# A change to a kernel

A Trainium2 kernel in raw Bass. Each change is traced through the code before it is run; then its result is given, and at the end why.

## The inputs

From the reference program:

~~~python
D_MODEL = 1024
BATCH = 1
SEQ = 1024
DEPTH = 1
DEC_BATCH = 1
DEC_SEQ = 512
PAST_LEN = 128
D_FF = 2816
N_HEADS_A = 8
N_KV_A = 2
HEAD_DIM_A = 64
GROUP_A = N_HEADS_A // N_KV_A
WINDOW = 128
BLOCK = 128
N_HEADS_B = 8
Q_LORA = 256
KV_LORA = 128
NOPE_B = 64
ROPE_B = 32
QK_DIM_B = NOPE_B + ROPE_B
V_DIM_B = 64
ROPE_THETA = 10000.0
EPS = 1e-6
A_Q = N_HEADS_A * HEAD_DIM_A
A_KV = N_KV_A * HEAD_DIM_A
IN_WIDTH = A_Q + 2 * A_KV + Q_LORA + KV_LORA + ROPE_B
MIX_WIDTH = N_HEADS_A * HEAD_DIM_A + N_HEADS_B * V_DIM_B
N_MOD = 9
kernel_name = "hymba_swa_mla_macaron_adaln_encoder"
_drawn_inputs = setup_inputs
def setup_inputs(seed: int = 0) -> dict:
    key = jax.random.key(seed)
    ks = jax.random.split(key, 32)
    f32 = jnp.float32
    def nrm(k, shape, std):
        return jax.random.normal(k, shape, f32) * std
    def gain(k, dim):
        return 1.0 + 0.02 * jax.random.normal(k, (DEPTH, dim), f32)
    L = DEPTH
    return {
        "x_prompt": nrm(ks[0], (BATCH, SEQ, D_MODEL), 1.0),
        "x_sample": nrm(ks[1], (DEC_BATCH, DEC_SEQ, D_MODEL), 1.0),
        "c_prompt": nrm(ks[2], (BATCH, D_MODEL), 1.0),
        "c_sample": nrm(ks[3], (DEC_BATCH, D_MODEL), 1.0),
        "ada_w": nrm(ks[4], (L, D_MODEL, N_MOD * D_MODEL), D_MODEL ** -0.5),
        "ada_b": nrm(ks[5], (L, N_MOD * D_MODEL), 0.02),
        "ffn1_norm": gain(ks[6], D_MODEL),
        "ffn1_wg": nrm(ks[7], (L, D_MODEL, D_FF), D_MODEL ** -0.5),
        "ffn1_wu": nrm(ks[8], (L, D_MODEL, D_FF), D_MODEL ** -0.5),
        "ffn1_wd": nrm(ks[9], (L, D_FF, D_MODEL), D_FF ** -0.5),
        "mix_norm": gain(ks[10], D_MODEL),
        "w_in": nrm(ks[11], (L, D_MODEL, IN_WIDTH), D_MODEL ** -0.5),
        "swa_q_norm": gain(ks[12], HEAD_DIM_A),
        "swa_k_norm": gain(ks[13], HEAD_DIM_A),
        "swa_sink": nrm(ks[14], (L, N_HEADS_A), 0.5),
        "mla_q_lora_norm": gain(ks[15], Q_LORA),
        "mla_w_uq": nrm(ks[16], (L, Q_LORA, N_HEADS_B * QK_DIM_B), Q_LORA ** -0.5),
        "mla_kv_lora_norm": gain(ks[17], KV_LORA),
        "mla_w_ukv": nrm(ks[18], (L, KV_LORA, N_HEADS_B * (NOPE_B + V_DIM_B)), KV_LORA ** -0.5),
        "mla_q_norm": gain(ks[19], QK_DIM_B),
        "mla_k_norm": gain(ks[20], QK_DIM_B),
        "w_out": nrm(ks[21], (L, MIX_WIDTH, D_MODEL), MIX_WIDTH ** -0.5),
        "ffn2_norm": gain(ks[22], D_MODEL),
        "ffn2_wg": nrm(ks[23], (L, D_MODEL, D_FF), D_MODEL ** -0.5),
        "ffn2_wu": nrm(ks[24], (L, D_MODEL, D_FF), D_MODEL ** -0.5),
        "ffn2_wd": nrm(ks[25], (L, D_FF, D_MODEL), D_FF ** -0.5),
        "final_norm": gain(ks[26], D_MODEL),
    }
def setup_inputs(seed=0):
    import zlib
    import numpy as np
    out = dict(_drawn_inputs(seed))
    spreads = {}
    factors = {'ffn1_norm': 6.682,
     'mix_norm': 8.0,
     'swa_q_norm': 8.0,
     'swa_k_norm': 8.0,
     'swa_sink': 8.0,
     'mla_q_lora_norm': 8.0,
     'mla_kv_lora_norm': 8.0,
     'mla_q_norm': 8.0,
     'mla_k_norm': 8.0,
     'ffn2_norm': 7.522,
     'final_norm': 2.823}
    for name, (base, spread) in spreads.items():
        noise = np.random.default_rng([zlib.crc32(name.encode()), seed]).standard_normal(out[name].shape)
        drawn = base * np.exp(spread * noise) if base else spread * noise
        out[name] = __import__('jax').numpy.asarray(drawn.astype(out[name].dtype))
    for name, factor in factors.items():
        out[name] = (out[name] * factor).astype(out[name].dtype)
    return out
~~~

## The kernel

This version passes the check below. Parts that the changes do not touch are left out, as marked.

~~~python
from contextlib import ExitStack
import concourse.bass as bass
import numpy as np
from concourse import mybir
F32 = mybir.dt.float32
F32R = mybir.dt.float32r
BF16 = mybir.dt.bfloat16
ALU = mybir.AluOpType
ACT = mybir.ActivationFunctionType
AX_X = mybir.AxisListType.X
P = 128
D = 1024
KD = D // P
S_PROMPT, S_SAMPLE = 1024, 512
TOK = S_PROMPT + S_SAMPLE
CH = 512
NCH = TOK // CH
NT = TOK // P
TPC = CH // P
F = 2816
FT = F // P
N_MOD = 9
NJ = N_MOD * KD
# ... lines 24 to 26 left out
QKB = NOPE + ROPE
QL, KVL = 256, 128
W_IN = HA * DA + 2 * KVA * DA + QL + KVL + ROPE
SH1, SC1, G1, SH2, SC2, G2, SH3, SC3, G3 = range(N_MOD)
ROW_G = NJ
ROW_QL = ROW_G + 3 * KD
ROW_KVL = ROW_QL + QL // P
ROW_QN = ROW_KVL + 1
ROW_KN = ROW_QN + 1
# ... lines 36 to 41 stand in the diff
            return ctx.enter_context(nc.semaphore(name))
        def sb(scope, name, shape, dt=F32):
            return scope.enter_context(nc.sbuf_tensor(name, shape, dt))
        PS = ctx.enter_context(nc.psum_tensor("PS", [P, 8, 512], F32))
        ident = sb(ctx, "ident", [P, P])
        ones = sb(ctx, "ones", [P, P])
# ... lines 48 to 79 stand in the diff
        x_out = sb(s4, "x_out", [P, 2, KD, P])
        y_sb = sb(s4, "y_sb", [P, 2, D])
        y_sq = sb(s4, "y_sq", [P, D])
        fgain = sb(s4, "fgain", [P, D])
        s4.close()
        sW.close()
        sA = ExitStack()
        q_ring = sb(sA, "q_ring", [P, QR, 2, CH], F32R)
        k_hi = sb(sA, "k_hi", [P, 2 * S_PROMPT], F32R)
        k_lo = sb(sA, "k_lo", [P, 2 * S_PROMPT], F32R)
        vv = sb(sA, "vv", [P, 2, S_PROMPT // P, 2, VB + 2])
# ... lines 91 to 161 left out
        row_plan = [(io["ada_b"].rearrange("a (r m) -> (a r) m", m=P), 0, NJ, P),
                    (io["ffn1_norm"].rearrange("a (r m) -> (a r) m", m=P), ROW_G, KD, P),
                    (io["mix_norm"].rearrange("a (r m) -> (a r) m", m=P), ROW_G + KD, KD, P),
                    (io["ffn2_norm"].rearrange("a (r m) -> (a r) m", m=P), ROW_G + 2 * KD, KD, P),
                    (io["mla_q_lora_norm"].rearrange("a (r m) -> (a r) m", m=P), ROW_QL, QL // P, P),
                    (io["mla_kv_lora_norm"], ROW_KVL, 1, P),
                    (io["mla_q_norm"][:, 0:NOPE], ROW_QN, 1, NOPE),
                    (io["mla_k_norm"][:, 0:NOPE], ROW_KN, 1, NOPE),
                    (io["c_prompt"].rearrange("a (r m) -> (a r) m", m=P), ROW_C, KD, P),
                    (io["c_sample"].rearrange("a (r m) -> (a r) m", m=P), ROW_C + KD, KD, P)]
        rows_landed = sem("rows_landed")
        consts_landed = sem("consts_landed")
        consts_set = sem("consts_set")
# ... lines 175 to 186 stand in the diff
        sq_used = sem("sq_used")
        root_ready = sem("root_ready")
        rstd_ready = sem("rstd_ready")
        xn_ready = sem("xn_ready")
        hi_ready = sem("hi_ready")
        h_ready = sem("h_ready")
        raw_landed = [sem(f"raw_landed{i}") for i in range(2)]
        w_hi_ready = sem("w_hi_ready")
        w_ready = sem("w_ready")
        ffn_steps = sem("ffn_steps")
        silu_done = sem("silu_done")
        prod_done = sem("prod_done")
        hid_hi_done = sem("hid_hi_done")
        hid_ready = sem("hid_ready")
        acc_done = sem("acc_done")
# ... lines 202 to 214 left out
        def start_counts(eng, owner):
            for s in Steps.made:
                if s.owner == owner:
                    eng.sem_inc(s.sem, 4 * len(s.steps))
# ... lines 219 to 262 left out
        block = ctx.enter_context(nc.Block())
        RS, WS, DS = 2, 3, 2
        NPAIR = FT // 2
        UNITS = 6
        PER_FFN = NPAIR * UNITS
        STEPS = NCH * 4 + NCH * KD
        def gu_step(f, it, n, c):
            return it * STEPS + (f * NPAIR * STEPS + STEPS + n * NCH + c + 1)
        def down_step(f, it, i):
# ... lines 272 to 282 stand in the diff
                        src = (wg, wu)[n % 2][:, :, bass.ds((it * 2 + n // 2) * P, P)]
                        dst = raw[:, n % RS, :].rearrange("p (k m) -> p k m", k=KD)
                    else:
# ... lines 286 to 326 stand in the diff
                        for t in range(2):
                            w = slice(m * P, (m + 1) * P)
                            col = slice(c * CH, (c + 1) * CH)
# ... lines 330 to 482 stand in the diff
                dve.memset(eps_col[:, i:i + 1], EPS * n)
# ... lines 484 to 510 stand in the diff
            for i in range(N_MW):
                if i >= RS:
                    sp.wait_ge(mw_ready, i - RS + 1)
                src, n = mix_pieces[i][0], mix_pieces[i][1]
                sp.dma_start(raw[:, i % RS, 0:n], src).then_inc(mw_landed[i % RS], 16)
        def mix_weight_hi(act):
            act.wait_ge(ffn_steps, gu_step(0, NPAIR - 1, 3, NCH - 1))
            for i in range(N_MW):
                _, n, hi, lo = mix_pieces[i]
                act.wait_ge(mw_landed[i % RS], 16 * (i // RS + 1))
                act.activation(hi, raw[:, i % RS, 0:n], ACT.Copy).then_inc(mw_hi_ready, 1)
        def mix_weight_lo(pool):
            for i in range(N_MW):
                _, n, hi, lo = mix_pieces[i]
                pool.wait_ge(mw_hi_ready, i + 1)
                pool.tensor_tensor(lo, raw[:, i % RS, 0:n], hi.bitcast(F32), ALU.subtract).then_inc(mw_ready, 1)
# ... lines 527 to 540 left out
        def pe_latent(pe, u):
            pe.wait_ge(vZ.sem, vZ.at(u, "ckv"))
            pe.wait_ge(aN.sem, aN.at(min(u + 1, NT - 1) if isinstance(u, int) else u + 1, "root"))
# ... lines 544 to 583 left out
        def act_n1(act, u):
            act.wait_ge(gN.sem, gN.at(u - 1, "h_lo"))
            act.activation(xs[:, :, :], XT[:, :, tok(u)], ACT.Square).then_inc(*aN.tick("square"))
# ... lines 587 to 591 left out
        def act_n3(act, u):
            act.wait_ge(vN.sem, vN.at(u, "h"))
            act.wait_ge(pZ.sem, pZ.at(u - 1, "z"))
            act.activation(ht_hi[:, :, :], hn[:, :, :], ACT.Copy).then_inc(*aN.tick("h_hi"))
# ... lines 596 to 604 left out
        def act_z2(act, u):
# ... lines 606 to 620 left out
            act.activation(krr[:, bass.ds(u, 1), :], kr_r[:, :].unsqueeze(1), ACT.Copy).then_inc(*aZ.tick("kr_kept"))
# ... lines 622 to 628 left out
        def act_m(act, u):
# ... lines 630 to 634 left out
            act.activation(s2_, PS[:, 6:8, 0:384], ACT.Square).then_inc(*aM.tick("q_copied"))
# ... lines 636 to 638 left out
            act.activation(vb_sb[:, :, 0:VB], kv[:, :, NOPE:NOPE + VB], ACT.Copy).then_inc(*aM.tick("v_copied"))
            act.wait_ge(vM.sem, vM.at(u, "q_sum"))
            act.activation(m_sq[:, :, 0:NOPE], kv[:, :, 0:NOPE], ACT.Square).then_inc(*aM.tick("k_square"))
            act.activation(st[:, 16:24], st[:, 16:24], ACT.Sqrt, bias=eps_col[:, 2:3]).then_inc(*aM.tick("q_root"))
# ... lines 643 to 645 left out
        def act_t(act, u):
            act.wait_ge(pT_.sem, pT_.at(u, "qT"))
            act.wait_ge(mq_written, (u - 1) * 32 + 64)
            act.activation(qT_st[:, 0, :, :].rearrange("p (b h) t -> p b (h t)", b=2), PS[0:QKB, 4:6, :], ACT.Copy,
                           scale=par[0:QKB, ROW_QN:ROW_QN + 1]).then_inc(*aT.tick("qT"))
            act.wait_ge(pT_.sem, pT_.at(u, "kT"))
            act.wait_ge(mk_written, (u - 1) * 32 + 64)
            act.activation(kT_st[:, 0, :, :].rearrange("p (b h) t -> p b (h t)", b=2), PS[0:QKB, 6:8, :], ACT.Copy,
                           scale=par[0:QKB, ROW_KN:ROW_KN + 1]).then_inc(*aT.tick("kT"))
# ... lines 655 to 662 left out
            dve.wait_ge(vN.sem, vN.at(u, "rstd"))
# ... lines 664 to 870 left out
        for first, n in seqs:
# ... lines 872 to 876 left out
        for seq, (first, n) in enumerate(seqs):
# ... lines 878 to 1036 left out
        def act_turn(act, un):
            if un.u in turn_no:
                act.wait_ge(o_turned, turn_no[un.u] + 1)
                dst, src = o_place(H_hi, un)
# ... lines 1041 to 1106 left out
        def dve_turn(dve, un):
            if un.u in turn_no:
                dve.wait_ge(o_hi_done, turn_no[un.u] + 1)
                dst, src = o_place(H_lo, un)
# ... lines 1111 to 1149 left out
        def attention_loads(sp):
# ... lines 1151 to 1178 left out
            def load_k(seq, head):
                first, n = seqs[seq]
# ... lines 1181 to 1190 left out
            def load_v(seq, pair):
                first, n = seqs[seq]
# ... lines 1193 to 1228 left out
        def wo_split_hi(act):
            act.wait_ge(o_turned, len(turns_out))
            with act.Fori(0, KD // 2) as it:
                for n in range(2):
                    act.wait_ge(wo_landed[n], it * 16 + 16)
                    act.wait_ge(wo_done, it * 6 + (3 * n + 3))
                    act.activation(W_hi[:, n, :], raw[:, n, :], ACT.Copy).then_inc(wo_hi, 1)
        def wo_split_lo(pool):
            pool.sem_inc(wo_ready, 2)
# ... lines 1238 to 1242 left out
        def wo_pe(pe):
            pe.wait_ge(o_lo_done, len(turns_out))
            with pe.Fori(0, KD // 2) as it:
                for n in range(2):
                    pe.wait_ge(wo_ready, it * 2 + (n + 3))
                    for c in range(NCH):
                        pe.wait_ge(wo_added, it * 6 + (3 * n + c + 1))
                        for k in range(KD):
                            w, col = slice(k * P, (k + 1) * P), slice(c * CH, (c + 1) * CH)
# ... lines 1252 to 1254 left out
        def wo_dve(dve):
            with dve.Fori(0, KD // 2) as it:
                for n in range(2):
                    for c in range(NCH):
                        dve.wait_ge(wo_done, it * 6 + (3 * n + c + 1 + 6))
                        xt = XT[:, bass.ds(it * 2 + n, 1), c * CH:(c + 1) * CH]
                        dve.scalar_tensor_tensor(out=xt, in0=PS[:, 3 * n + c, :].unsqueeze(1),
                                                 scalar=hgate[:, 1, bass.ds(it * 2 + n, 1), c:c + 1], in1=xt,
                                                 op0=ALU.mult, op1=ALU.add).then_inc(wo_added, 1)
        def last_pe(pe):
            pe.sem_inc(y_turned, 2)
# ... lines 1266 to 1282 left out
        def last_dve(dve):
            dve.sem_inc(y_scaled, 2)
            dve.wait_ge(fgain_landed, 16)
            with dve.Fori(0, NT // 2) as it:
                for n in range(2):
                    dve.wait_ge(y_turned, it * 2 + (n + 1))
                    dve.tensor_copy(x_out[:, n, :, :], XT[:, :, bass.ds((it * 2 + n) * P, P)]).then_inc(x_staged, 1)
                for n in range(2):
                    dve.wait_ge(y_root, it * 2 + (n + 1))
                    dve.reciprocal(y_st[:, n, 1:2], y_st[:, n, 1:2]).then_inc(y_rstd, 1)
# ... lines 1293 to 1297 left out
        def last_dma(sp):
            sp.wait_ge(acc_done, DS + 2 * NPAIR * NCH * KD)
            sp.dma_start(fgain[:, :], io["final_norm"][0, :].partition_broadcast(P)).then_inc(fgain_landed, 16)
            sp.sem_inc(y_written[0], 16)
            sp.sem_inc(y_written[1], 16)
            for y, first, tiles in ((io["y_prompt"], 0, S_PROMPT // P), (io["y_sample"], S_PROMPT // P, S_SAMPLE // P)):
                with sp.Fori(0, tiles // 2) as it:
                    for n in range(2):
                        sp.wait_ge(y_scaled, it * 2 + (first + n + 3))
                        sp.dma_start(y[0, bass.ds((it * 2 + n) * P, P), :], y_sb[:, n, :]).then_inc(y_written[n], 16)
            for n in range(2):
                sp.wait_ge(y_written[n], 16 + 16 * NT // 2)
        @block.sync
        def _(sp):
            sp.sem_inc(va_written, 16)
            sp.sem_inc(sw_written, 16)
            sp.sem_inc(vb_written, 16)
            sp.sem_inc(mq_written, 32)
            sp.sem_inc(mk_written, 32)
# ... lines 1317 to 1321 left out
            wo_loads(sp)
            sp.wait_ge(wo_ready, KD + 2)
            ffn_loads(sp, 1)
            last_dma(sp)
        @block.tensor
        def _(pe):
# ... lines 1328 to 1334 stand in the diff
            wo_pe(pe)
            norm_pe(pe, 1)
            ffn_pe(pe, 1)
            last_pe(pe)
        @block.scalar
# ... lines 1340 to 1346 stand in the diff
            attention_act(act)
            wo_split_hi(act)
            act.wait_ge(wo_done, 6 + KD * NCH)
            act.wait_ge(wo_added, 6 + KD * NCH)
            norm_act(act, 1)
            ffn_act(act, 1)
            last_act(act)
        @block.vector
        def _(dve):
# ... lines 1356 to 1363 stand in the diff
            norm_dve(dve, 1)
            ffn_dve(dve, 1)
            last_dve(dve)
        @block.gpsimd
        def _(pool):
            start_counts(pool, "pool")
            pool.sem_inc(w_ready, RS)
# ... lines 1371 to 1394 left out
def kernel(**inputs):
# ... lines 1396 to 1398 left out
    arrays, io = {}, {}
    def given(name, a):
        arrays[f"in_{name}"] = a
        io[name] = nc.dram_tensor(f"in_{name}", a.shape, mybir.dt.from_np(a.dtype), kind="ExternalInput").ap()
# ... lines 1403 to 1406 left out
    for name, s in (("y_prompt", S_PROMPT), ("y_sample", S_SAMPLE)):
        io[name] = nc.dram_tensor(f"out_{name}", (1, s, D), F32, kind="ExternalOutput").ap()
# ... lines 1409 to 1411 left out
~~~

## The check

Each version is built for the chip and then run in the instruction-level simulator with its race detector on. The run must end, and the outputs must be finite and agree with the reference within bounds. A version can fail by a data race, a semaphore race, a deadlock, NaN or inf, wrong values, a read of memory that it has not written, or a refusal by the build. The simulator fills memory that was never written with NaN and refuses most reads of bytes that still belong to an earlier tile.

## Change 1, to the kernel above

~~~diff
--- before.py
+++ after.py
@@ -36,6 +36,11 @@
 ROW_C = ROW_KN + 1
 NROW = ROW_C + 2 * KD
 QR, PR, MR = 4, 3, 5
+AR = 3
+ADA_FIRST = 3 * KD
+ADA_ITS = 8
+ADA_PER = (NJ - ADA_FIRST) // ADA_ITS
+ADA_AT = (1, 2, 3, 7, 8, 9)
 def build(nc, io):
     with ExitStack() as ctx:
         def sem(name):
@@ -48,32 +53,39 @@
         eps_col = sb(ctx, "eps_col", [P, 3])
         par = sb(ctx, "par", [P, NROW])
         mod = sb(ctx, "mod", [P, NJ, NCH])
-        hscale = sb(ctx, "hscale", [P, 3, KD, NCH])
-        hgate = sb(ctx, "hgate", [P, 3, KD, NCH])
+        by_block = mod[:, :, :].rearrange("p (b r k) c -> p b r k c", b=3, r=3)
+        hscale, hgate = by_block[:, :, 1, :, :], by_block[:, :, 2, :, :]
         y_st = sb(ctx, "y_st", [P, 2, 2])
+        silu_c = sb(ctx, "silu_c", [P, KD, 2])
         XT = sb(ctx, "XT", [P, KD, TOK])
         s0 = ExitStack()
-        ADA_SLOTS = 6
-        ada_w_sb = sb(s0, "ada_w_sb", [P, ADA_SLOTS, KD, CH])
+        ada_w_sb = sb(s0, "ada_w_sb", [P, 2, KD, NCH, CH])
         s0.close()
         sH = ExitStack()
         H_hi = sb(sH, "H_hi", [P, KD, TOK], F32R)
         H_lo = sb(sH, "H_lo", [P, KD, TOK], F32R)
+        s1 = ExitStack()
+        XR = 4
+        x_in = sb(s1, "x_in", [P, XR, D])
+        s1.close()
         sW = ExitStack()
         W_hi = sb(sW, "W_hi", [P, 3, KD * P], F32R)
         W_lo = sb(sW, "W_lo", [P, 3, KD * P], F32R)
         raw = sb(sW, "raw", [P, 2, KD * P])
-        tmp = sb(sW, "tmp", [P, 2, CH])
+        ada_r = sb(sW, "ada_r", [P, AR, 2, P])
+        ada_acc = sb(sW, "ada_acc", [P, 2, 2, P])
         s2 = ExitStack()
         rows = sb(s2, "rows", [P, P])
-        silu_c = sb(s2, "silu_c", [P, 2, KD])
-        x_in = sb(s2, "x_in", [P, 2, D])
+        ada_row = sb(s2, "ada_row", [2, 2, CH])
         x_sq = sb(s2, "x_sq", [P, 2, CH])
-        rstd = sb(s2, "rstd", [P, CH])
+        rstd = sb(s2, "rstd", [P, NCH, CH])
         xn = sb(s2, "xn", [P, 2, CH])
         s2.close()
         s3 = ExitStack()
         hid_hi = sb(s3, "hid_hi", [P, 2, TOK], F32R)
+        s3t = ExitStack()
+        hid_g = sb(s3t, "hid_g", [P, 2, TOK])
+        s3t.close()
         hid_lo = sb(s3, "hid_lo", [P, 2, TOK], F32R)
         s3.close()
         s4 = ExitStack()
@@ -175,12 +187,16 @@
         par_psum = sem("par_psum")
         par_ready = sem("par_ready")
         silu_ready = sem("silu_ready")
-        x_landed = [sem(f"x_landed{i}") for i in range(2)]
+        x_landed = [sem(f"x_landed{i}") for i in range(XR)]
         x_turned = sem("x_turned")
         x_kept_v = sem("x_kept_v")
         x_kept_s = sem("x_kept_s")
-        ada_landed = [sem(f"ada_landed{i}") for i in range(ADA_SLOTS)]
-        ada_used = sem("ada_used")
+        ada_landed = [sem(f"ada_landed{i}") for i in range(6)]
+        ada_used, ada_kept, ada_turned = sem("ada_used"), sem("ada_kept"), sem("ada_turned")
+        ada_r_landed = [sem(f"ada_r_landed{i}") for i in range(AR)]
+        ada_chain = sem("ada_chain")
+        ada_red, ada_mod_kept = sem("ada_red"), sem("ada_mod_kept")
+        gate_ready = sem("gate_ready")
         mod_copied = sem("mod_copied")
         mod_ready = sem("mod_ready")
         sq_ready = sem("sq_ready")
@@ -272,11 +288,29 @@
             return it * STEPS + (f * NPAIR * STEPS + STEPS + 4 * NCH + i + 1)
         def pair_start(f, it):
             return it * STEPS + (f * NPAIR * STEPS + STEPS)
+        def ffn_rounds(eng, f, body):
+            if f == 1:
+                with eng.Fori(0, NPAIR) as it:
+                    body(it, False)
+                return
+            body(0, False)
+            with eng.Fori(1, 1 + ADA_ITS) as it:
+                body(it, True)
+            with eng.Fori(1 + ADA_ITS, NPAIR) as it:
+                body(it, False)
+        def ada_unit(it, r):
+            return it * ADA_PER + (r - ADA_PER)
+        def ada_load(sp, it, r):
+            for q in range(KD // 2):
+                i = r * (KD // 2) + q
+                sp.wait_ge(ada_chain, ada_unit(it, r) * KD + (2 * q - 2 * AR + 2 + 2 * AR))
+                src = ada_src[:, 2 * q:2 * q + 2, bass.ds((ada_unit(it, r) + ADA_FIRST) * P, P)]
+                sp.dma_start(ada_r[:, i % AR, :, :], src).then_inc(ada_r_landed[i % AR], 16)
         def ffn_loads(sp, f):
             wg, wu, wd = (io[f"ffn{f + 1}_{w}"][0] for w in ("wg", "wu", "wd"))
             wg = wg.rearrange("(k p) f -> p k f", p=P)
             wu = wu.rearrange("(k p) f -> p k f", p=P)
-            with sp.Fori(0, NPAIR) as it:
+            def body(it, ada):
                 for n in range(UNITS):
                     sp.wait_ge(w_ready, it * UNITS + (f * PER_FFN + n + 1))
                     if n < 4:
@@ -286,41 +320,77 @@
                         src = wd[bass.ds((it * 2 + n - 4) * P, P), :]
                         dst = raw[:, n % RS, :]
                     sp.dma_start(dst, src).then_inc(raw_landed[n % RS], 16)
+                    if n == 1 and f == 0 and isinstance(it, int):
+                        for b in range(4, 6):
+                            ada_block_load(sp, b)
+                    for r in ((), (), (0,), (), (1, 2), (3, 4, 5))[n] if ada else ():
+                        ada_load(sp, it, r)
+            ffn_rounds(sp, f, body)
         def ffn_split_hi(act, f, it, n):
             act.wait_ge(raw_landed[n % RS], (it * (UNITS // RS) + (f * PER_FFN + n - n % RS) // RS + 1) * 16)
             act.wait_ge(ffn_steps, pair_start(f, it - 1) + 4 * NCH if n == 0 else
                         pair_start(f, it) + (0, 0, 0, NCH, 2 * NCH, 3 * NCH)[n])
             act.activation(W_hi[:, n % WS, :], raw[:, n % RS, :], ACT.Copy).then_inc(w_hi_ready, 1)
+        def ada_sum(dve, it, r):
+            a = r % 2
+            dve.wait_ge(ada_red, ada_unit(it, r) + 1)
+            for k in range(KD):
+                i = r * (KD // 2) + k // 2
+                if k % 2 == 0:
+                    dve.wait_ge(ada_r_landed[i % AR], it * (ADA_PER * (KD // 2) // AR * 16) +
+                                 (i // AR + 1 - ADA_PER * (KD // 2) // AR) * 16)
+                if k > 0:
+                    dve.wait_ge(ada_chain, ada_unit(it, r) * KD + (k + 2 * AR))
+                for s in range(2):
+                    acc_, w, c = ada_acc[:, a, s, :], ada_r[:, i % AR, k % 2, :], silu_c[:, k, s:s + 1]
+                    if k == 0:
+                        mm = dve.tensor_scalar(acc_, w, c, None, ALU.mult)
+                    else:
+                        mm = dve.scalar_tensor_tensor(out=acc_, in0=w, scalar=c, in1=acc_, op0=ALU.mult, op1=ALU.add)
+                mm.then_inc(ada_chain, 1)
         def ffn_split_lo(pool, f):
             base = f * PER_FFN
-            with pool.Fori(0, NPAIR) as it:
+            def body(it, ada):
                 for n in range(UNITS):
                     pool.wait_ge(w_hi_ready, it * UNITS + (base + n + 1))
                     pool.tensor_tensor(W_lo[:, n % WS, :], raw[:, n % RS, :], W_hi[:, n % WS, :].bitcast(F32),
                                        ALU.subtract).then_inc(w_ready, 1)
+            ffn_rounds(pool, f, body)
         def three_pass(pe, out, w_hi, w_lo, m_hi, m_lo, first, last):
             pe.matmul(out, w_hi, m_hi, start=first, stop=False)
             pe.matmul(out, w_hi, m_lo, start=False, stop=False)
             return pe.matmul(out, w_lo, m_hi, start=False, stop=last)
+        def ada_reduce(pe, it, r):
+            if r == 0:
+                pe.wait_ge(acc_done, it * (NCH * KD) + DS)
+            pe.wait_ge(ada_chain, ada_unit(it, r) * KD + (KD + 2 * AR))
+            for s in range(2):
+                mm = pe.matmul(PS[:, 6, 2 * r + s:2 * r + s + 1], ada_acc[:, r % 2, s, :], ones[:, 0:1],
+                               start=True, stop=True)
+            mm.then_inc(ada_red, 1)
         def ffn_pe(pe, f):
-            with pe.Fori(0, NPAIR) as it:
+            def body(it, ada):
                 for n in range(4):
                     t, role = n // 2, n % 2
                     pe.wait_ge(w_ready, it * UNITS + (f * PER_FFN + n + 1 + RS))
                     for c in range(NCH):
                         if n == 0:
                             pe.wait_ge(h_ready, (f * NCH + c + 2) * KD)
-                        pe.wait_ge((silu_done, prod_done)[role], it * 6 + (f * FT * NCH + t * NCH + c + 1))
+                        pe.wait_ge((silu_done, hid_ready)[role], it * 6 + (f * FT * NCH + t * NCH + c + 1))
                         for k in range(KD):
                             col = slice(c * CH, (c + 1) * CH)
                             w = slice(k * P, (k + 1) * P)
                             mm = three_pass(pe, PS[:, 3 * role + c, :], W_hi[:, n % WS, w], W_lo[:, n % WS, w],
                                             H_hi[:, k, col], H_lo[:, k, col], k == 0, k == KD - 1)
                         mm.then_inc(ffn_steps, 1)
+                        if ada and n * NCH + c in ADA_AT:
+                            ada_reduce(pe, it, ADA_AT.index(n * NCH + c))
                 for t in range(2):
                     pe.wait_ge(w_ready, it * UNITS + (f * PER_FFN + 5 + t + RS))
+                if ada:
+                    pe.wait_ge(ada_mod_kept, it)
                 for c in range(NCH):
-                    pe.wait_ge(hid_ready, it * 6 + (f * FT * NCH + NCH + c + 1 + 2))
+                    pe.wait_ge(hid_ready, it * 6 + (f * FT * NCH + NCH + c + 1 + 3))
                     for m in range(KD):
                         i = c * KD + m
                         pe.wait_ge(acc_done, it * (NCH * KD) + (f * NPAIR * NCH * KD + i + 1))
@@ -330,153 +400,254 @@
                             mm = three_pass(pe, PS[:, 6 + i % DS, :], W_hi[:, 1 + t, w], W_lo[:, 1 + t, w],
                                             hid_hi[:, t, col], hid_lo[:, t, col], t == 0, t == 1)
                         mm.then_inc(ffn_steps, 1)
+            ffn_rounds(pe, f, body)
         def ffn_act(act, f):
-            with act.Fori(0, NPAIR) as it:
+            def body(it, ada):
                 for n in range(4):
-                    ffn_split_hi(act, f, it, n)
+                    if f == 1 or n == 3 or not isinstance(it, int):
+                        ffn_split_hi(act, f, it, n)
                 for t in range(2):
                     for c in range(NCH + 1):
                         if c < NCH:
-                            i = t * NCH + c
                             act.wait_ge(ffn_steps, gu_step(f, it, 2 * t, c))
-                            act.wait_ge(hid_ready, it * 6 + (f * FT * NCH + i + 1))
-                            act.activation(tmp[:, i % 2, :], PS[:, c, :], ACT.Silu).then_inc(silu_done, 1)
+                            act.activation(hid_g[:, t, c * CH:(c + 1) * CH], PS[:, c, :], ACT.Silu).then_inc(silu_done, 1)
                         if c > 0:
                             i = t * NCH + c - 1
                             act.wait_ge(prod_done, it * 6 + (f * FT * NCH + i + 1 + 3))
                             if i == 0:
                                 act.wait_ge(ffn_steps, pair_start(f, it))
-                            act.activation(hid_hi[:, t, (c - 1) * CH:c * CH], tmp[:, i % 2, :],
+                            act.activation(hid_hi[:, t, (c - 1) * CH:c * CH], PS[:, 3 + c - 1, :],
                                            ACT.Copy).then_inc(hid_hi_done, 1)
                     if t == 0:
                         ffn_split_hi(act, f, it, 4)
                         ffn_split_hi(act, f, it, 5)
+            ffn_rounds(act, f, body)
+        def ada_mods(dve, it):
+            dve.wait_ge(ada_red, it * ADA_PER + 2)
+            out = PS[:, 6, 0:2 * ADA_PER].rearrange("p (j s) -> p j s", s=2)
+            for c in range(NCH):
+                mm = dve.tensor_tensor(mod[:, bass.ds(it * ADA_PER + (ADA_FIRST - ADA_PER), ADA_PER), c],
+                                       out[:, :, int(c * CH >= S_PROMPT)],
+                                       par[:, bass.ds(it * ADA_PER + (ADA_FIRST - ADA_PER), ADA_PER)], ALU.add)
+            mm.then_inc(ada_mod_kept, 1)
         def ffn_dve(dve, f):
             g = 2 * f
-            with dve.Fori(0, NPAIR) as it:
+            def body(it, ada):
                 for t in range(2):
+                    for r in range(3 * t, 3 * t + 3) if ada else ():
+                        ada_sum(dve, it, r)
                     for c in range(NCH):
                         i = t * NCH + c
                         dve.wait_ge(silu_done, it * 6 + (f * FT * NCH + i + 1 + 3))
                         dve.wait_ge(ffn_steps, gu_step(f, it, 2 * t + 1, c))
-                        dve.tensor_tensor(tmp[:, i % 2, :], tmp[:, i % 2, :], PS[:, 3 + c, :],
-                                          ALU.mult).then_inc(prod_done, 1)
+                        col = slice(c * CH, (c + 1) * CH)
+                        dve.tensor_tensor(PS[:, 3 + c, :], hid_g[:, t, col], PS[:, 3 + c, :], ALU.mult).then_inc(prod_done, 1)
                         dve.wait_ge(hid_hi_done, it * 6 + (f * FT * NCH + i + 1))
-                        col = slice(c * CH, (c + 1) * CH)
-                        dve.tensor_tensor(hid_lo[:, t, col], tmp[:, i % 2, :], hid_hi[:, t, col].bitcast(F32),
+                        dve.tensor_tensor(hid_lo[:, t, col], PS[:, 3 + c, :], hid_hi[:, t, col].bitcast(F32),
                                           ALU.subtract).then_inc(hid_ready, 1)
+                        if ada and i == NCH:
+                            ada_mods(dve, it)
                 for i in range(NCH * KD):
                     c, m = i // KD, i % KD
                     dve.wait_ge(ffn_steps, down_step(f, it, i))
                     xt = XT[:, m, c * CH:(c + 1) * CH]
                     dve.scalar_tensor_tensor(out=xt, in0=PS[:, 6 + i % DS, :], scalar=hgate[:, g, m, c:c + 1], in1=xt,
                                              op0=ALU.mult, op1=ALU.add).then_inc(acc_done, 1)
+            ffn_rounds(dve, f, body)
+        def later_mods(dve):
+            dve.wait_ge(ada_mod_kept, ADA_ITS)
+            for b in (1, 2):
+                for c in range(NCH):
+                    sc, g = (SC1, SC2, SC3)[b] * KD, (G1, G2, G3)[b] * KD
+                    dve.scalar_tensor_tensor(out=hscale[:, b, :, c], in0=mod[:, sc:sc + KD, c], scalar=1.0,
+                                             in1=par[:, ROW_G + b * KD:ROW_G + (b + 1) * KD],
+                                             op0=ALU.add, op1=ALU.mult)
+                    mm = dve.tensor_scalar(hgate[:, b, :, c], mod[:, g:g + KD, c], (0.5, 1.0, 0.5)[b], None, ALU.mult)
+            mm.then_inc(gate_ready, 1)
+            dve.wait_ge(gate_ready, 2)
+        def sums_act(act, f, c):
+            i, col = f * NCH + c, slice(c * CH, (c + 1) * CH)
+            for j, k in enumerate((4, 5, 6, 7, 0, 1, 2, 3)):
+                if f == 0 and j == 4:
+                    act.wait_ge(x_kept_v, 2 + TPC * (c + 1))
+                act.wait_ge(sq_used, i * KD + (j + 1))
+                act.activation(x_sq[:, j % 2, :], XT[:, k, col], ACT.Square).then_inc(sq_ready, 1)
+        def root_act(act, f, c):
+            i = f * NCH + c
+            act.wait_ge(sq_used, i * KD + (KD + 2))
+            act.activation(rstd[:, c, :], PS[:, 6, :], ACT.Sqrt, bias=eps_col[:, 0:1],
+                           scale=1.0 / D).then_inc(root_ready, 1)
+        def sums_pe(pe, f, c):
+            i = f * NCH + c
+            pe.wait_ge(root_ready, i + 1)
+            for j in range(KD):
+                pe.wait_ge(sq_ready, i * KD + (j + 1))
+                pe.matmul(PS[:, 6, :], ones[:, :], x_sq[:, j % 2, :], start=(j == 0),
+                          stop=(j == KD - 1)).then_inc(sq_used, 1)
+        def root_dve(dve, f, c):
+            i = f * NCH + c
+            dve.wait_ge(root_ready, i + 2)
+            dve.reciprocal(rstd[:, c, :], rstd[:, c, :]).then_inc(rstd_ready, 1)
+        def apply_act(act, f, c):
+            i, col = f * NCH + c, slice(c * CH, (c + 1) * CH)
+            for k in range(KD):
+                act.wait_ge(xn_ready, i * KD + (k + 1))
+                act.activation(H_hi[:, k, col], xn[:, k % 2, :], ACT.Identity,
+                               bias=mod[:, (SH1, SH3)[f] * KD + k, c:c + 1]).then_inc(hi_ready, 1)
+        def apply_dve(dve, f, c):
+            i, col = f * NCH + c, slice(c * CH, (c + 1) * CH)
+            dve.wait_ge(rstd_ready, i + 1)
+            for k in range(KD + 1):
+                if k < KD:
+                    dve.wait_ge(h_ready, (i + 1) * KD + max(k - 1, 0))
+                    dve.scalar_tensor_tensor(out=xn[:, k % 2, :], in0=XT[:, k, col],
+                                             scalar=hscale[:, 2 * f, k, c:c + 1], in1=rstd[:, c, :],
+                                             op0=ALU.mult, op1=ALU.mult).then_inc(xn_ready, 1)
+                if k > 0:
+                    j = k - 1
+                    dve.wait_ge(hi_ready, i * KD + (j + 1))
+                    dve.scalar_tensor_tensor(out=H_lo[:, j, col], in0=xn[:, j % 2, :],
+                                             scalar=mod[:, (SH1, SH3)[f] * KD + j, c:c + 1],
+                                             in1=H_hi[:, j, col].bitcast(F32),
+                                             op0=ALU.add, op1=ALU.subtract).then_inc(h_ready, 1)
         def norm_act(act, f):
-            n = f * NCH
-            with act.Fori(0, NCH) as c:
-                col = bass.ds(c * CH, CH)
-                for k in range(KD):
-                    act.wait_ge(sq_used, (c + n) * KD + (k + 1))
-                    act.activation(x_sq[:, k % 2, :], XT[:, k, col], ACT.Square).then_inc(sq_ready, 1)
-                act.wait_ge(sq_used, (c + n) * KD + (KD + 2))
-                act.wait_ge(h_ready, (c + n + 1) * KD)
-                act.activation(rstd[:, :], PS[:, 6, :], ACT.Sqrt, bias=eps_col[:, 0:1],
-                               scale=1.0 / D).then_inc(root_ready, 1)
-                for k in range(KD):
-                    act.wait_ge(xn_ready, (c + n) * KD + (k + 1))
-                    act.activation(H_hi[:, k, col], xn[:, k % 2, :], ACT.Identity,
-                                   bias=mod[:, (SH1, SH3)[f] * KD + k, bass.ds(c, 1)]).then_inc(hi_ready, 1)
+            for c in range(NCH):
+                sums_act(act, f, c)
+                root_act(act, f, c)
+                apply_act(act, f, c)
         def norm_pe(pe, f):
-            n = f * NCH
-            with pe.Fori(0, NCH) as c:
-                pe.wait_ge(root_ready, c + (n + 1))
-                for k in range(KD):
-                    pe.wait_ge(sq_ready, (c + n) * KD + (k + 1))
-                    pe.matmul(PS[:, 6, :], ones[:, :], x_sq[:, k % 2, :], start=(k == 0),
-                              stop=(k == KD - 1)).then_inc(sq_used, 1)
+            for c in range(NCH):
+                sums_pe(pe, f, c)
         def norm_dve(dve, f):
-            n = f * NCH
-            with dve.Fori(0, NCH) as c:
-                col = bass.ds(c * CH, CH)
-                dve.wait_ge(root_ready, c + (n + 2))
-                dve.reciprocal(rstd[:, :], rstd[:, :]).then_inc(rstd_ready, 1)
-                dve.wait_ge(rstd_ready, c + (n + 1))
-                for k in range(KD + 1):
-                    if k < KD:
-                        dve.wait_ge(h_ready, (c + n + 1) * KD + max(k - 1, 0))
-                        dve.scalar_tensor_tensor(out=xn[:, k % 2, :], in0=XT[:, k, col],
-                                                 scalar=hscale[:, 2 * f, k, bass.ds(c, 1)], in1=rstd[:, :],
-                                                 op0=ALU.mult, op1=ALU.mult).then_inc(xn_ready, 1)
-                    if k > 0:
-                        j = k - 1
-                        dve.wait_ge(hi_ready, (c + n) * KD + (j + 1))
-                        dve.scalar_tensor_tensor(out=H_lo[:, j, col], in0=xn[:, j % 2, :],
-                                                 scalar=mod[:, (SH1, SH3)[f] * KD + j, bass.ds(c, 1)],
-                                                 in1=H_hi[:, j, col].bitcast(F32),
-                                                 op0=ALU.add, op1=ALU.subtract).then_inc(h_ready, 1)
-        ADA_G = NJ * P // CH
+            for c in range(NCH):
+                root_dve(dve, f, c)
+                apply_dve(dve, f, c)
         ada_src = io["ada_w"][0].rearrange("(k p) n -> p k n", p=P)
+        def ada_home(b):
+            return (b % 2, b // 2) if b < 4 else (b - 4, 2)
+        def ada_block_load(sp, b):
+            half, c = ada_home(b)
+            sp.dma_start(ada_w_sb[:, half, :, c, :], ada_src[:, :, b * CH:(b + 1) * CH]).then_inc(ada_landed[b], 16)
         def start_loads(sp):
             sp.wait_ge(consts_set, 1)
             for src, r0, nr, w in row_plan:
                 sp.dma_start(rows[r0:r0 + nr, 0:w], src).then_inc(rows_landed, 16)
             sp.dma_start(ident[:, :], io["ident"]).then_inc(consts_landed, 16)
-            for x, first, tiles in ((io["x_prompt"], 0, S_PROMPT // P), (io["x_sample"], S_PROMPT // P, S_SAMPLE // P)):
-                with sp.Fori(0, tiles // 2) as it:
-                    for i in range(2):
-                        sp.wait_ge(x_turned, it * 2 + (first + i + 1))
-                        sp.dma_start(x_in[:, i, :], x[0, bass.ds((it * 2 + i) * P, P), :]).then_inc(x_landed[i], 16)
-            with sp.Fori(0, ADA_G // ADA_SLOTS) as it:
-                for i in range(ADA_SLOTS):
-                    sp.wait_ge(ada_used, it * ADA_SLOTS + (i + 1))
-                    sp.dma_start(ada_w_sb[:, i, :, :], ada_src[:, :, bass.ds((it * ADA_SLOTS + i) * CH, CH)]) \
-                      .then_inc(ada_landed[i], 16)
+            for t in range(NT):
+                x, r = (io["x_prompt"], t * P) if t < S_PROMPT // P else (io["x_sample"], t * P - S_PROMPT)
+                if t >= XR:
+                    sp.wait_ge(x_turned, 2 + t - XR + 1)
+                sp.dma_start(x_in[:, t % XR, :], x[0, r:r + P, :]).then_inc(x_landed[t % XR], 16)
+            for b in range(4):
+                ada_block_load(sp, b)
+        def x_turn(pe, c):
+            for t in range(c * TPC, (c + 1) * TPC):
+                i = t % 2
+                pe.wait_ge(x_landed[t % XR], (t // XR + 1) * 16)
+                pe.wait_ge(x_kept_v, t + 1)
+                pe.wait_ge(x_kept_s, t + 1)
+                for k in range(KD):
+                    mm = pe.transpose(PS[:, 2 * i + k // 4, (k % 4) * P:(k % 4 + 1) * P],
+                                      x_in[:, t % XR, k * P:(k + 1) * P], ident[:, :])
+                mm.then_inc(x_turned, 1)
+        def ada_bank(b):
+            return (7, 4)[b % 2]
+        def ada_block(pe, b):
+            half, c = ada_home(b)
+            pe.wait_ge(ada_landed[b], 16)
+            if b == 1:
+                pe.wait_ge(par_ready, 1)
+            if b >= 2:
+                pe.wait_ge(ada_kept, b - 1)
+            for k in range(KD):
+                mm = pe.matmul(PS[0:2, ada_bank(b), :], silu_c[:, k, :], ada_w_sb[:, half, k, c, :],
+                               start=(k == 0), stop=(k == KD - 1))
+            mm.then_inc(ada_used, 1)
+        def ada_turn(pe, b):
+            pe.wait_ge(ada_kept, b + 1)
+            if b >= 4:
+                pe.wait_ge(x_kept_v, NT + 2)
+            for j in range(CH // P):
+                o = (b * (CH // P) + j) * 2
+                mm = pe.transpose(PS[:, 5 if b < 4 else 0, o:o + 2], ada_row[:, b % 2, j * P:(j + 1) * P], ident[0:2, 0:2])
+            mm.then_inc(ada_turned, 1)
         def start_pe(pe):
             pe.sem_inc(x_turned, 2)
-            pe.sem_inc(ada_used, ADA_SLOTS)
             pe.sem_inc(sq_used, 2)
             pe.sem_inc(ffn_steps, STEPS)
+            pe.sem_inc(ada_red, 2)
             pe.wait_ge(rows_landed, 16 * len(row_plan))
             pe.wait_ge(consts_landed, 16)
             pe.transpose(PS[:, 4, 0:NROW], rows[0:NROW, :], ident[0:NROW, 0:NROW]).then_inc(par_psum, 1)
-            with pe.Fori(0, NT // 2) as it:
-                for i in range(2):
-                    pe.wait_ge(x_landed[i], (it + 1) * 16)
-                    pe.wait_ge(x_kept_v, it * 2 + (i + 1))
-                    pe.wait_ge(x_kept_s, it * 2 + (i + 1))
-                    for k in range(KD):
-                        mm = pe.transpose(PS[:, 2 * i + k // 4, (k % 4) * P:(k % 4 + 1) * P],
-                                          x_in[:, i, k * P:(k + 1) * P], ident[:, :])
-                    mm.then_inc(x_turned, 1)
+            x_turn(pe, 0)
+            x_turn(pe, 1)
+            sums_pe(pe, 0, 0)
+            x_turn(pe, 2)
             pe.wait_ge(silu_ready, 1)
-            with pe.Fori(0, ADA_G // ADA_SLOTS) as it:
-                for i in range(ADA_SLOTS):
-                    pe.wait_ge(ada_landed[i], (it + 1) * 16)
-                    for j in range(CH // P):
-                        for k in range(KD):
-                            mm = pe.matmul(PS[:, 5, bass.ds((it * ADA_SLOTS + i) * (2 * CH // P) + 2 * j, 2)],
-                                           ada_w_sb[:, i, k, j * P:(j + 1) * P], silu_c[:, :, k],
-                                           start=(k == 0), stop=(k == KD - 1))
-                    mm.then_inc(ada_used, 1)
+            ada_block(pe, 0)
+            sums_pe(pe, 0, 1)
+            ada_block(pe, 1)
+            ada_turn(pe, 0)
+            sums_pe(pe, 0, 2)
+            for b in range(2, 6):
+                ada_block(pe, b)
+                if b != 4:
+                    ada_turn(pe, b - 1)
+                if b % 2 == 1:
+                    ada_turn(pe, b)
+        def x_keep(act, c):
+            for t in range(c * TPC, (c + 1) * TPC):
+                act.wait_ge(x_turned, t + 3)
+                act.activation(XT[:, 4:8, t * P:(t + 1) * P],
+                               PS[:, 2 * (t % 2) + 1, :].rearrange("p (k m) -> p k m", k=4), ACT.Copy) \
+                   .then_inc(x_kept_s, 1)
+        def ada_keep(act, b):
+            act.wait_ge(ada_used, b + 1)
+            if b >= 2:
+                act.wait_ge(ada_turned, b - 1)
+            act.activation(ada_row[:, b % 2, :], PS[0:2, ada_bank(b), :], ACT.Copy).then_inc(ada_kept, 1)
         def start_act(act):
             act.sem_inc(x_kept_s, 2)
             act.sem_inc(silu_done, 3)
             act.sem_inc(root_ready, 1)
             act.wait_ge(par_psum, 1)
-            act.activation(silu_c[:, :, :], PS[:, 4, ROW_C:ROW_C + 2 * KD].rearrange("p (s k) -> p s k", s=2),
-                           ACT.Silu).then_inc(silu_ready, 1)
-            with act.Fori(0, NT // 2) as it:
-                for i in range(2):
-                    act.wait_ge(x_turned, it * 2 + (i + 3))
-                    act.activation(XT[:, 4:8, bass.ds((it * 2 + i) * P, P)],
-                                   PS[:, 2 * i + 1, :].rearrange("p (k m) -> p k m", k=4), ACT.Copy) \
-                       .then_inc(x_kept_s, 1)
+            act.activation(silu_c[:, :, :].rearrange("p k s -> p s k"),
+                           PS[:, 4, ROW_C:ROW_C + 2 * KD].rearrange("p (s k) -> p s k", s=2), ACT.Silu) \
+               .then_inc(silu_ready, 1)
+            x_keep(act, 0)
+            x_keep(act, 1)
+            sums_act(act, 0, 0)
+            root_act(act, 0, 0)
+            x_keep(act, 2)
+            sums_act(act, 0, 1)
+            root_act(act, 0, 1)
+            ada_keep(act, 0)
+            sums_act(act, 0, 2)
+            ada_keep(act, 1)
+            root_act(act, 0, 2)
+            ada_keep(act, 2)
+            ada_keep(act, 3)
             act.wait_ge(mod_ready, 1)
+            apply_act(act, 0, 0)
+            act.wait_ge(x_turned, NT + 2)
+            ffn_split_hi(act, 0, 0, 0)
+            ffn_split_hi(act, 0, 0, 1)
+            ada_keep(act, 4)
+            apply_act(act, 0, 1)
+            ada_keep(act, 5)
+            apply_act(act, 0, 2)
+            ffn_split_hi(act, 0, 0, 2)
+        def x_keep_dve(dve, c):
+            for t in range(c * TPC, (c + 1) * TPC):
+                dve.wait_ge(x_turned, t + 3)
+                dve.tensor_copy(XT[:, 0:4, t * P:(t + 1) * P],
+                                PS[:, 2 * (t % 2), :].rearrange("p (k m) -> p k m", k=4)).then_inc(x_kept_v, 1)
         def start_dve(dve):
             dve.sem_inc(x_kept_v, 2)
+            dve.sem_inc(ada_chain, 2 * AR)
             dve.sem_inc(prod_done, 3)
             dve.sem_inc(h_ready, KD)
-            dve.sem_inc(hid_ready, 2)
+            dve.sem_inc(hid_ready, 3)
             dve.sem_inc(acc_done, 2)
             dve.memset(ones[:, :], 1.0)
             for i, n in enumerate((1, DA, QKB)):
@@ -484,27 +655,38 @@
             dve.memset(rows[:, :], 1.0).then_inc(consts_set, 1)
             dve.wait_ge(silu_ready, 1)
             dve.tensor_copy(par[:, :], PS[:, 4, 0:NROW]).then_inc(par_ready, 1)
-            with dve.Fori(0, NT // 2) as it:
-                for i in range(2):
-                    dve.wait_ge(x_turned, it * 2 + (i + 3))
-                    dve.tensor_copy(XT[:, 0:4, bass.ds((it * 2 + i) * P, P)],
-                                    PS[:, 2 * i, :].rearrange("p (k m) -> p k m", k=4)).then_inc(x_kept_v, 1)
+            x_keep_dve(dve, 0)
+            x_keep_dve(dve, 1)
+            root_dve(dve, 0, 0)
+            x_keep_dve(dve, 2)
+            root_dve(dve, 0, 1)
+            root_dve(dve, 0, 2)
             dve.wait_ge(par_ready, 1)
-            dve.wait_ge(ada_used, ADA_SLOTS + ADA_G)
-            out = PS[:, 5, 0:2 * NJ].rearrange("p (j s) -> p j s", s=2)
+            dve.wait_ge(ada_turned, 4)
+            out = PS[:, 5, 0:2 * ADA_FIRST].rearrange("p (j s) -> p j s", s=2)
             for c in range(NCH):
-                dve.tensor_tensor(mod[:, :, c], out[:, :, int(c * CH >= S_PROMPT)], par[:, 0:NJ],
-                                  ALU.add).then_inc(mod_copied, 1)
-            dve.wait_ge(mod_copied, NCH)
-            for b in range(3):
-                for c in range(NCH):
-                    sc, g = (SC1, SC2, SC3)[b] * KD, (G1, G2, G3)[b] * KD
-                    dve.scalar_tensor_tensor(out=hscale[:, b, :, c], in0=mod[:, sc:sc + KD, c], scalar=1.0,
-                                             in1=par[:, ROW_G + b * KD:ROW_G + (b + 1) * KD],
-                                             op0=ALU.add, op1=ALU.mult)
-                    mm = dve.tensor_scalar(hgate[:, b, :, c], mod[:, g:g + KD, c], (0.5, 1.0, 0.5)[b], None, ALU.mult)
+                mm = dve.tensor_tensor(mod[:, 0:2 * KD, c], out[:, 0:2 * KD, int(c * CH >= S_PROMPT)], par[:, 0:2 * KD], ALU.add)
+            mm.then_inc(mod_copied, 1)
+            dve.wait_ge(mod_copied, 1)
+            for c in range(NCH):
+                mm = dve.scalar_tensor_tensor(out=hscale[:, 0, :, c], in0=mod[:, SC1 * KD:(SC1 + 1) * KD, c], scalar=1.0,
+                                              in1=par[:, ROW_G:ROW_G + KD], op0=ALU.add, op1=ALU.mult)
             mm.then_inc(mod_ready, 1)
             dve.wait_ge(mod_ready, 1)
+            apply_dve(dve, 0, 0)
+            apply_dve(dve, 0, 1)
+            dve.wait_ge(ada_used, 6)
+            apply_dve(dve, 0, 2)
+            dve.wait_ge(ada_turned, 6)
+            out = PS[:, 0, 0:2 * ADA_FIRST].rearrange("p (j s) -> p j s", s=2)
+            for c in range(NCH):
+                mm = dve.tensor_tensor(mod[:, 2 * KD:3 * KD, c], out[:, 2 * KD:3 * KD, int(c * CH >= S_PROMPT)],
+                                       par[:, 2 * KD:3 * KD], ALU.add)
+            mm.then_inc(mod_copied, 1)
+            dve.wait_ge(mod_copied, 2)
+            mm = dve.tensor_scalar(hgate[:, 0, :, :], mod[:, G1 * KD:(G1 + 1) * KD, :], 0.5, None, ALU.mult)
+            mm.then_inc(gate_ready, 1)
+            dve.wait_ge(gate_ready, 1)
         WP = W_IN // 2
         def mix_weight_loads(sp):
             sp.wait_ge(w_ready, PER_FFN + RS)
@@ -1328,7 +1510,6 @@
             start_counts(pe, "pe")
             pe.sem_inc(wo_done, 6)
             start_pe(pe)
-            norm_pe(pe, 0)
             ffn_pe(pe, 0)
             mix_pe(pe)
             attention_pe(pe)
@@ -1340,7 +1521,6 @@
         def _(act):
             start_counts(act, "act")
             start_act(act)
-            norm_act(act, 0)
             ffn_act(act, 0)
             mix_weight_hi(act)
             mix_act(act)
@@ -1356,8 +1536,8 @@
             start_counts(dve, "dve")
             dve.sem_inc(wo_added, 6)
             start_dve(dve)
-            norm_dve(dve, 0)
             ffn_dve(dve, 0)
+            later_mods(dve)
             mix_dve(dve)
             attention_dve(dve)
             wo_dve(dve)
~~~

### Trace

1. Hunks in order.
- Constants: AR=3, ADA_FIRST=24, ADA_ITS=8, ADA_PER=(72-24)/8=6, ADA_AT.
- Buffers: hscale and hgate become views of mod. silu_c moves to ctx. ada_w_sb becomes [P,2,KD,NCH,CH] under H_hi/H_lo. x_in gets 4 slots under W_hi/W_lo. tmp goes; ada_r, ada_acc and ada_row arrive. rstd becomes per chunk. hid_g shares bytes with hid_lo.
- Semaphores: 4 x_landed, 6 ada_landed, 3 ada_r_landed, plus ada_kept, ada_turned, ada_chain, ada_red, ada_mod_kept and gate_ready.
- FFN: ffn_rounds splits the loop into 1, 8 and 2 trips. ada_load, ada_sum, ada_reduce (bank 6) and ada_mods ride in the 8 trips. The product now goes to banks 3..5.
- Norm: split into sums, root and apply; the f=0 half moves into the start functions.
- Start: six ada blocks in banks 7/4, turned into bank 5 (b<4) or bank 0 (b>=4).
- Engine blocks: the norm calls for f=0 go, and later_mods comes.

2. ada_w_sb over H. One half is 8*1536*4 = 48 KiB, the size of H_hi, and [k][c][512] matches H's columns. Blocks 0 to 3 therefore lie in chunks 0 and 1 of H_hi and H_lo, and blocks 4 and 5 in chunk 2. Does apply overwrite a live block? Chunks 0 and 1 are written after mod_ready, which follows `dve.wait_ge(ada_turned, 4)`. Chunk 2 follows `dve.wait_ge(ada_used, 6)` on the vector engine, and the scalar engine follows through xn_ready. The overlay is ordered.

3. x_in over W. x_in is 16 KiB, covering W_hi (12 KiB) and W_lo slot 0. Before the first split stands `act.wait_ge(x_turned, NT + 2)`, which is 14 = 2 + 12 turns. The pool writes W_lo only after w_hi_ready. raw starts 24 KiB in, clear of x_in, so its early loads are harmless.

4. hid over s2. In KiB: rows 0 to 0.5, ada_row to 4.5, x_sq to 8.5, rstd to 14.5, xn to 18.5. hid_hi is 0 to 12 and hid_g 12 to 24. hid_g(0, c=1), at 14 to 16, overlaps xn slot 0, which H_lo j=6 of chunk 2 reads. Can silu for c=1 precede that read? In body 0 the scalar engine first does `ffn_split_hi` for n=3, which needs pair_start+3, so gate chunk 2 must be done. That gate waited for h_ready >= (0+2+2)*8 = 32, which means all H_lo writes. This overlap is closed.

5. hid_g and hid_lo share bytes. In trip `it` the silu waits for gu_step of this trip. The tensor engine issues that matmul after the downs of the trip before, and by the Trainium skill's TensorE page matmuls complete in program order. The old hid_lo has been read by then.

6. Start-up counts. sums_pe(0,0) waits for root_ready 1 (initial 1). ada_block 1 waits for par_ready before bank 4; ada_block 2 waits for ada_kept 1. ada_keep(2) waits for ada_turned 1, which the tensor engine reaches after block 1. Blocks 4 and 5 are loaded once w_ready reaches 2, its initial value. No cycle appears here.

7. Bank 0 for blocks 4 and 5. The writer is `PS[:, 5 if b < 4 else 0, o:o + 2]`, columns 32 to 47. The earlier x copies are covered by `pe.wait_ge(x_kept_v, NT + 2)`. The reader is the vector engine, with `out = PS[:, 0, 0:2 * ADA_FIRST]`, after apply_dve(0,2) and `dve.wait_ge(ada_turned, 6)`. Who writes bank 0 next, and does that writer wait for this read?

8. The tensor engine ends start_pe with ada_turn(5) and enters ffn_pe at it=0, n=0, c=0, whose output is `PS[:, 3 * role + c, :]`, bank 0, with start=True. Its waits are:
- w_ready >= 0+0+1+2 = 3. The initial value is 2, and the first pool subtraction gives 3. The scalar engine splits n=0 right after apply_act(0,0), so this is met early.
- h_ready >= (0+0+2)*8 = 16. The initial 8 plus chunk 0's 8 meet it before apply_dve(0,1).
- silu_done >= 1. `act.sem_inc(silu_done, 3)` meets it at once.

None of the three is incremented after the bank 0 read. gate_ready and mod_copied, which follow that read, are waited on only by the vector engine.

9. Could an indirect wait order them? ada_turn(5) waits for ada_kept 6, so the scalar engine has finished apply_act(0,1) and ada_keep(5). The vector engine may then only be entering apply_dve(0,2), with 8 xn and 8 H_lo operations ahead of its bank 0 read. The tensor engine meanwhile has nothing left to wait for at c=0. Only c=2 waits for h_ready 32, and that is too late for bank 0 and still before the read. No chain closes it.

10. Effect. Matmuls write all 512 columns of bank 0 on all partitions while, or before, the vector engine reads columns 32 to 47. By the Trainium skill's PSUM page the hardware does not arbitrate two engines on one bank and quadrant. G1 would also come from gate products instead of the turned modulation, but the missing order is met first.

11. Remaining places.
- Bank 5: read after ada_turned 4, and that read precedes apply, hence h_ready 16, before the up matmuls write it.
- Bank 4: ada_turn(5) waited for ada_kept 6 before the up matmul of c=1.
- Bank 6 in trip it=1: ada_reduce r=0 waits for acc_done >= 24+2 = 26, so all 24 earlier downs are drained. The downs of that trip wait for ada_mod_kept >= 1, which follows ada_mods. In the last ada trip, it=8, the values are 194 and 8.
- ada_acc: r=0 at it=1 is unit 0 and waits for ada_red 1 (initial 2). r=2 waits for 3, the reduce of r=0.
- Operands: `dve.tensor_tensor(PS[:, 3 + c, :], hid_g..., PS...)` has one PSUM input and an fp32 output, which is legal.

12. Weighing. The overlays and the loop counts close. The order between `out = PS[:, 0, 0:2 * ADA_FIRST]` and the first gate matmul does not: every printed wait of that matmul is met without the read. The forecast is a data race on PSUM bank 0 between the tensor and vector engines, reported ahead of any wrong value.

Verdict before the run: it fails with a data race (chance of passing: 4 in 100).

### Result

The version failed with a data race.

~~~text
PsumBankConflict: PSUM bank conflict (core 0): DVE READ(PS) and the earlier PE WRITE(PS) both use PSUM bank 0, partitions 0-31, and nothing orders them: the earlier instruction is PE instruction #217 and engine DVE is only synchronized with PE instructions through #193.
Prior Instruction I-1286 :  PE Matmult out=[dt.float32@PS_set:[[4096, 128], [1, 512]]] in=[dt.float32r@H_hi_set+10752:[[12288, 128], [1, 512]], dt.float32r@W_lo_set+896:[[3072, 128], [1, 128]]] start_tensor_calc=False stop_tensor_calc=True tile_size=(128, 128) tile_position=(0, 0)  update:S[ffn_steps]++1
Current Instruction I-9650 : DVE TensorTensor wait:S[ada_turned]>=6 out=[dt.float32@mod_set+48:[[216, 128], [3, 8]]] in=[dt.float32@PS_set+32:[[4096, 128], [2, 8]], dt.float32@par_set+16:[[117, 128], [1, 8]]] op=AluOpType.add 
~~~

## Trying a fix

Steps 7 to 9 found this fault. Instruction I-9650 waits for ada_turned 6 and reads PS_set+32, bank 0, as step 7 says; I-1286, PE #217, is a gate matmul into that bank. DVE is ordered only through PE #193. A repair needs a bank whose next writer follows this read; bank 6 qualifies through hid_ready.

~~~diff
--- before.py
+++ after.py
@@ -570,5 +570,5 @@
             for j in range(CH // P):
                 o = (b * (CH // P) + j) * 2
-                mm = pe.transpose(PS[:, 5 if b < 4 else 0, o:o + 2], ada_row[:, b % 2, j * P:(j + 1) * P], ident[0:2, 0:2])
+                mm = pe.transpose(PS[:, 5 if b < 4 else 6, o:o + 2], ada_row[:, b % 2, j * P:(j + 1) * P], ident[0:2, 0:2])
             mm.then_inc(ada_turned, 1)
         def start_pe(pe):
@@ -679,5 +679,5 @@
             apply_dve(dve, 0, 2)
             dve.wait_ge(ada_turned, 6)
-            out = PS[:, 0, 0:2 * ADA_FIRST].rearrange("p (j s) -> p j s", s=2)
+            out = PS[:, 6, 0:2 * ADA_FIRST].rearrange("p (j s) -> p j s", s=2)
             for c in range(NCH):
                 mm = dve.tensor_tensor(mod[:, 2 * KD:3 * KD, c], out[:, 2 * KD:3 * KD, int(c * CH >= S_PROMPT)],
~~~

Before ada_turn(4), ada_kept 5 implies that root_act(0, 2), the last reader of bank 6, is done. Its next writer, the first down matmul, waits for hid_ready 7, which needs vector work after the G1 read; ada_reduce starts only at it=1. The gate matmul does not wait on that read, so no cycle arises, and no count or size changes. The remaining risk is a second fault in the recounted overlays or in left-out mixer lines. Chance of passing: 86 in 100.

The patched version passed the check.

The run confirms that the patch cures the fault in the simulator; the patched version was not run on a chip. The two edits only work together, as writer and reader of one bank. The sentence before the run that a repair needs another bank is too strict: a wait for `gate_ready` 1 on the tensor engine before its first gate matmul would also order the read, at the price of holding that group back. No wait is added, and the first gate group may still start before the G1 read, so the change gives up nothing. `pe.wait_ge(x_kept_v, NT + 2)` stays, though it guarded bank 0 and bank 6 does not need it.

## Why change 1 failed

A parked PSUM result needs its reader finished before a write that overwrites it starts. Where another engine makes that write, a wait in its chain has to supply this. Before the change, the modulation was read from bank 5 ahead of `mod_ready` and the norm, so each `h_ready` that a gate matmul waits for came after the read. Moving the G1 read behind `apply_dve(dve, 0, 2)` removed that cover.

A chip could be harmed (not run): matmuls can overwrite the values for G1 before the read, and the Trainium skill's PSUM page says the hardware does not arbitrate a same-bank, same-quadrant overlap.

The trace in hindsight. Steps 8 and 9 decided it: the chunk 0 gate group can start without the bank 0 read, and h_ready 32 comes only at chunk 2. One sentence in step 8 is false as written: "None of the three is incremented after the bank 0 read". silu_done and w_ready keep rising through the FFN; the true fact is that the values 3, 16 and 1 are reached without the read. The G1 corruption of step 10 was not seen in a run; the patched version, reading bank 6, does not have it. The closures in steps 2 to 6 and 11 agree with the pass of the patched version, in the simulator only.

To carry over. When a late PSUM result is parked in a bank that the next phase writes, list the waits that stand before that phase's first write to the bank, those of earlier instructions on its engine included, and find one that can be met only after the parked result's reader has finished.
